# A change to a kernel

A Trainium2 kernel in raw Bass for eight cores. Each change is traced through the code before it is run; then its result is given, and at the end why.

## The inputs

From the reference program:

~~~python
D_MODEL = 1024
BATCH = 4
SEQ = 8192
DEPTH = 2
NORM_EPS = 1e-5
N_EVEN = (DEPTH + 1) // 2
N_ODD = DEPTH // 2
POOL_WINDOWS = (2, 4, 8, 16)
N_POOL_GROUPS = len(POOL_WINDOWS)
POOL_WIDTH = D_MODEL
POOL_GC = POOL_WIDTH // N_POOL_GROUPS
CONV_WIDTH = D_MODEL
CONV_K = 3
EVEN_WIDTH = POOL_WIDTH + CONV_WIDTH
EVEN_IN = POOL_WIDTH + 3 * CONV_WIDTH + EVEN_WIDTH
HEAD_DIM = 64
N_HEADS = D_MODEL // HEAD_DIM
N_KV_HEADS = 2
GROUP = N_HEADS // N_KV_HEADS
ATTN_WIDTH = N_HEADS * HEAD_DIM
KV_WIDTH = N_KV_HEADS * HEAD_DIM
ODD_IN = ATTN_WIDTH + 2 * KV_WIDTH + ATTN_WIDTH
WINDOW = 128
Q_BLOCK = 128
ROPE_THETA = 500000.0
ROT_DIMS = HEAD_DIM // 4
def setup_inputs(seed: int = 0) -> dict:
    key = jax.random.key(seed)
    ks = jax.random.split(key, 16)
    nrm = jax.random.normal
    f32 = jnp.float32
    x = nrm(ks[0], (BATCH, SEQ, D_MODEL), f32)
    positions = jnp.broadcast_to(jnp.arange(SEQ, dtype=jnp.int32), (BATCH, SEQ))
    norm_g = 1.0 + 0.02 * nrm(ks[1], (DEPTH, D_MODEL), f32)
    w_in_even = nrm(ks[2], (N_EVEN, D_MODEL, EVEN_IN), f32) * D_MODEL ** -0.5
    w_pool = nrm(ks[3], (N_EVEN, N_POOL_GROUPS, POOL_GC, POOL_GC), f32) * POOL_GC ** -0.5
    pool_scale = 1.0 + 0.02 * nrm(ks[4], (N_EVEN, POOL_WIDTH), f32)
    conv_w = nrm(ks[5], (N_EVEN, CONV_K, CONV_WIDTH), f32) * CONV_K ** -0.5
    w_out_even = nrm(ks[6], (N_EVEN, EVEN_WIDTH, D_MODEL), f32) * EVEN_WIDTH ** -0.5
    w_in_odd = nrm(ks[7], (N_ODD, D_MODEL, ODD_IN), f32) * D_MODEL ** -0.5
    b_in_odd = 0.02 * nrm(ks[8], (N_ODD, ODD_IN), f32)
    attn_sinks = nrm(ks[9], (N_ODD, N_HEADS), f32)
    w_out_odd = nrm(ks[10], (N_ODD, ATTN_WIDTH, D_MODEL), f32) * ATTN_WIDTH ** -0.5
    b_out_odd = 0.02 * nrm(ks[11], (N_ODD, D_MODEL), f32)
    final_norm_g = 1.0 + 0.02 * nrm(ks[12], (D_MODEL,), f32)
    return {"x": x, "positions": positions, "norm_g": norm_g,
            "w_in_even": w_in_even, "w_pool": w_pool, "pool_scale": pool_scale,
            "conv_w": conv_w, "w_out_even": w_out_even,
            "w_in_odd": w_in_odd, "b_in_odd": b_in_odd, "attn_sinks": attn_sinks,
            "w_out_odd": w_out_odd, "b_out_odd": b_out_odd,
            "final_norm_g": final_norm_g}
~~~

## The kernel

This version passes the check below. Parts that the changes do not touch are left out, as marked.

~~~python
from contextlib import ExitStack
import numpy as np
import concourse.bass as bass
import concourse.mybir as mybir
from concourse.bass_utils import run_bass_kernel_spmd
F32 = mybir.dt.float32
BF16 = mybir.dt.bfloat16
I32 = mybir.dt.int32
AF = mybir.ActivationFunctionType
ALU = mybir.AluOpType
AX = mybir.AxisListType
NCORES = 8
# ... lines 13 to 24 left out
TILE_BLOCKS = [list(range(4 * i, 4 * i + 4)) for i in range(7)] + [[28], [29, 30, 31, 32]]
# ... lines 26 to 29 left out
NT1 = 8
NB1 = 32
# ... lines 32 to 36 left out
C_BZ = 57
C_INVF = 65
C_NEG = 66
C_MHALF = 67
C_KV = 68
NCST = 70
R_BOUT = 0
R_FG = 1024
NROW = 2048
# ... lines 46 to 48 left out
W1_K, W1_V, W1_Q, W1_Z, W1_O = 0, 1, 2, 10, 18
class Signal:
# ... lines 51 to 58 left out
    def inc(self, key):
        self.n += self.step
        self.at[key] = self.n
        return self.sem, self.step
    def of(self, key):
# ... lines 64 to 78 stand in the diff
    + ["xk%d" % i for i in range(2)]
)
def layer0_steps():
    steps = []
    first = TILE_BLOCKS[0]
    for pair in (first[:2], first[2:], ["h"]):
        for what in ("n0s", "n0y", "n0T"):
            steps += [(what, 0, b) for b in pair]
    late = []
    for i, blocks in enumerate(TILE_BLOCKS):
# ... lines 89 to 97 left out
        rest = nxt[2:]
# ... lines 99 to 101 left out
        for st, b in enumerate(blocks):
# ... lines 103 to 107 left out
            if rest_T:
                steps.append(rest_T.pop(0))
            if st >= 2:
                steps.append(("n1T", i, blocks[st - 2]))
            if st >= 1:
                steps.append(("n1y", i, blocks[st - 1]))
        steps += rest_T
        late = [[("n1s", i, blocks[-1])] + ([("n1T", i, blocks[-2])] if len(blocks) > 1 else [])
                + [("n1y", i, blocks[-1])], [("n1T", i, blocks[-1])]]
        if not nxt:
            for part in late:
# ... lines 119 to 171 stand in the diff
            orders[eng].append((now + lag, no, (name, i, j)))
    return {eng: [step for _, _, step in sorted(steps)] for eng, steps in orders.items()}
def build():
    sig = {name: Signal() for name in COMPUTE}
    sig.update({name: Signal(16) for name in DMAS})
    bank_of = {}
    write_program(sig, bank_of)
    return write_program(sig, bank_of)
def custom_ap(ap, dims):
    return type(ap)(tensor=ap.tensor, offset=ap.offset, ap=dims)
def write_program(sig, bank_of):
    nc = bass.Bass("TRN2", target_bir_lowering=False)
    stack = ExitStack()
    for name, s in sig.items():
        s.bind(stack.enter_context(nc.semaphore("s_" + name)))
    mm = sig["mm"]
# ... lines 188 to 199 left out
    rowc_d = din("rowc", [128, NROW])
# ... lines 201 to 204 left out
    y1_d = nc.dram_tensor("y1d", [NB0, 128, 1024], BF16, kind="Internal").ap()
    q_d = nc.dram_tensor("qd", [2, 128, 8, 512], BF16, kind="Internal").ap()
    tab_d = nc.dram_tensor("tabd", [24, TL], F32, kind="Internal").ap()
    def sbuf(where, name, shape, dt):
        return where.enter_context(nc.sbuf_tensor(name, shape, dt))
# ... lines 210 to 216 stand in the diff
    frs = sbuf(stack, "frs", [128, 32], F32)
    a0 = ExitStack()
    we = sbuf(a0, "we", [128, 48, 1024], BF16)
# ... lines 220 to 226 left out
    SW = [sbuf(a0, "SW%d" % i, [128, 512], F32) for i in range(2)]
# ... lines 228 to 235 left out
    a1 = ExitStack()
    w1 = sbuf(a1, "w1", [128, 26, 1024], BF16)
    yL = sbuf(a1, "yL", [128, 2, 4, 8, 128], BF16)
    tq = sbuf(a1, "tq", [128, 2, 512], F32)
    tk = sbuf(a1, "tk", [32, 2, 512], F32)
    rt = sbuf(a1, "rt", [128, 4, 512], F32)
# ... lines 242 to 248 stand in the diff
    nm = sbuf(a1, "nm", [128, 2, 16], F32)
    dm = sbuf(a1, "dm", [128, 2, 16], F32)
    es = sbuf(a1, "es", [128, 2, 16], F32)
    mx = sbuf(a1, "mx", [128, 2, 4], F32)
    den = sbuf(a1, "den", [128, 4, 4], F32)
    P = sbuf(a1, "P", [128, 2, 2, 8, 128], BF16)
    PF = sbuf(a1, "PF", [128, 2, 8, 128], BF16)
    PU = sbuf(a1, "PU", [128, 2, 8, 128], BF16)
    PL = sbuf(a1, "PL", [128, 2, 8, 128], BF16)
# ... lines 258 to 269 stand in the diff
        return cst[:, i:i + 1]
    def we_chunk(kind, idx, part):
        if kind == "B":
            return we[:, 4 * idx + part, :]
        return we[:, 32 + 8 * part + idx, :]
# ... lines 275 to 280 left out
    order = [(s[0][1], s[2]) for s in l0 if s[0] in ("n0s", "n1s")]
    for no, who in enumerate(order):
# ... lines 283 to 290 left out
    def unit_free(i, k):
        no = unit_no(i, k) - 2
# ... lines 293 to 301 left out
    def layer0_done(e):
        for b in range(25, 33):
            e.wait_ge(*sig["hs%d" % (b % 8)].of(b))
        e.wait_ge(*sig["ys1"].of(31))
        e.wait_ge(*sig["ys0"].of(32))
        e.wait_ge(*sig["ybf"].of(("1", 32)))
        e.wait_ge(*sig["bmul"].of((LAST0, 7)))
        e.wait_ge(*sig["abig"].of(last_unit))
        e.wait_ge(*sig["wtail"].of(last_unit))
# ... lines 311 to 313 left out
    def _(e):
        e.dma_start(out=cst[:], in_=cst_d).then_inc(*sig["cstd"].inc(0))
        e.dma_start(out=SU[0][:, 0:264].bitcast(I32), in_=pos16).then_inc(*sig["posd"].inc(0))
        def load_x(b):
            if b != "h" and b >= 8:
                e.wait_ge(*sig["ybf"].of(("1", b - 8)))
                if b > 8:
                    e.wait_ge(*sig["hs%d" % (b % 8)].of(b - 8))
            if b == 7:
                e.wait_ge(*sig["ybf"].of(("0", "h")))
            e.dma_start(out=h[:, hslot[b], :], in_=x_ext[HIST + 128 * b:HIST + 128 * b + 128, :]).then_inc(
                *sig["x%d" % hslot[b]].inc(b))
        for b in TILE_BLOCKS[0]:
            load_x(b)
        e.dma_start(out=h[0:16, 7, :], in_=x_ext[0:16, :]).then_inc(*sig["xh"].inc(0))
# ... lines 329 to 334 stand in the diff
                e.wait_ge(*sig["resid"].of((0, b, 1)))
                e.dma_start(out=h1_d[128 * (b - 1):128 * b, :], in_=h[:, hslot[b], :]).then_inc(
                    *sig["hs%d" % hslot[b]].inc(b))
            if what == "n1T":
                e.wait_ge(*sig["y1d"].of(b))
                e.dma_start(out=y1_d[b], in_=y1s[:, b % 2, :]).then_inc(*sig["ys%d" % (b % 2)].inc(b))
            if (what, i, b) == ("unit",) + last_unit:
                e.wait_ge(*mm.of(("z",) + last_unit))
                e.dma_start(out=vec[:], in_=vec_d).then_inc(*sig["vecd"].inc(0))
# ... lines 344 to 346 left out
                for st in range(4):
                    e.wait_ge(*sig["ys%d" % ((1 + st) % 2)].of(1 + st))
                    e.dma_start(out=yL[:, 0, st, :, :].rearrange("p k t -> p (k t)"), in_=y1_d[1 + st]).then_inc(
# ... lines 350 to 382 left out
        for what, i, j in l1["SP"]:
# ... lines 384 to 426 left out
    def _(e):
# ... lines 428 to 447 left out
        def transposes(key, ends, src, banks):
            b = claim(banks, key, *ends)
            p = ps[:, b, :].bitcast(BF16)
            for kc in range(8):
                r = e.transpose(out=p[:, kc * 128:(kc + 1) * 128], in_=src[:, kc * 128:(kc + 1) * 128], identity=identb[:])
            r.then_inc(*mm.inc(key))
        e.wait_ge(*sig["ident"].of(0))
        for what, i, b in l0:
# ... lines 456 to 463 left out
            elif what in ("n0T", "n1T"):
                ly = what[1]
# ... lines 466 to 512 left out
            if what == "op":
                st = TILE_BLOCKS[i].index(b)
# ... lines 515 to 528 left out
        def proj1(key, w, src, n, ends):
            b = claim(proj_bank(), key, *ends)
            wk = w.rearrange("p (k n) -> p k n", k=8)
            for kc in range(8):
                r = e.matmul(out=ps[:, b, 0:n], lhsT=wk[:, kc, :], rhs=src(kc), start=kc == 0, stop=kc == 7)
            r.then_inc(*mm.inc(key))
        def y_tile(i):
            if i < 0:
                return lambda kc: yL[:, 1, 0, kc, :]
            return lambda kc: yL[:, i % 2, :, kc, :]
        arrived = set()
        for what, i, j in layer1_tensor_order():
            n = 128 if i < 0 else 512
            if what in "kqv" and i >= 0 and i not in arrived:
                arrived.add(i)
                for st in range(4):
                    e.wait_ge(*sig["yl%d" % (4 * (i % 2) + st)].of(4 * i + st))
            if what == "k":
                if i < 0:
                    e.wait_ge(*sig["wl2"].of("w1"))
                    e.wait_ge(*sig["yl4"].of(-1))
                proj1(("kl", i), w1[:, W1_K, :], y_tile(i), n, [("kcp", i)])
            if what == "q":
                if i == 0 and j in (0, 4):
                    e.wait_ge(*sig["wl%d" % (3 + j // 4)].of("w1"))
                proj1(("ql", i, j), w1[:, W1_Q + j, :], y_tile(i), n, [("rt", (i, j)) if j < 2 else ("qcp", (i, j))])
# ... lines 555 to 561 stand in the diff
                for st in range(1 if i < 0 else 4):
                    for kc in range(8):
                        lhs = yL[:, 1, 0, kc, :] if i < 0 else yL[:, i % 2, st, kc, :]
# ... lines 565 to 571 stand in the diff
                    e.wait_ge(*(sig["kcy"].of((t - 1, 0)) if t else sig["kad"].of(-1)))
                    e.wait_ge(*sig["kad"].of(t))
                pr = (4 * i + j) % 2
                b = claim([2 * pr, 2 * pr + 1], ("sc", i, j), ("pexp", (i, j)))
                for c2 in range(2):
# ... lines 577 to 587 stand in the diff
                    e.wait_ge(*sig["pu"].of((i, j // 2)))
                    e.wait_ge(*sig["pl"].of((i, j // 2)))
                if st == 0 and j == 0:
                    e.wait_ge(*sig["vd"].of(t))
                    e.wait_ge(*(sig["kcy"].of((t - 1, 1)) if t else sig["vd"].of(-1)))
                b = claim([5], ("pv", i, j), ("nrm", (i, j)))
                for c2 in range(2):
                    for kv in range(2):
                        hh = 4 * (j % 2) + 2 * c2 + kv
                        o = 128 * (2 * c2 + kv)
                        e.matmul(out=ps[:, b, o:o + 65], lhsT=PU[:, u, hh, :], rhs=vaug[:, t % 2, st, kv, :], start=True,
                                 stop=False)
# ... lines 600 to 605 stand in the diff
            if what == "op":
                if i == 0 and j == 0:
                    e.wait_ge(*sig["wl7"].of("w1"))
# ... lines 609 to 618 stand in the diff
        def act(out, in_, func, **kw):
            return e.activation(out=out, in_=in_, func=func, **kw)
        e.wait_ge(*sig["cstd"].of(0))
        e.wait_ge(*sig["ropd"].of("sin"))
        act(SU[0][:, 0:264], SW[0][:, 0:264], AF.Sin).then_inc(*sig["tsin"].inc("sin"))
        act(SU[1][:, 0:264], SW[0][:, 0:264], AF.Sin, scale=-1.0).then_inc(*sig["tsin"].inc("nsin"))
        e.wait_ge(*sig["ropd"].of("cos"))
        act(SW[1][:, 0:264], SZ[0][:, 0:264], AF.Sin).then_inc(*sig["tsin"].inc("cos"))
        e.wait_ge(*sig["tsin"].of("cos"))
# ... lines 628 to 630 left out
        for what, i, b in l0:
            if what in ("n0s", "n1s"):
                ly = what[1]
# ... lines 634 to 645 left out
            if what in ("n0y", "n1y"):
                ly = what[1]
# ... lines 648 to 651 left out
                act(ybuf[0:p, yslot[who], :], h[0:p, hslot[b], :], AF.Copy,
                    scale=rstd[0:p, int(ly), ncol(b):ncol(b) + 1]).then_inc(*sig["ybf"].inc(who))
            if what == "unit":
# ... lines 655 to 658 left out
                if i == 0:
# ... lines 660 to 669 left out
                    hb = bank_of[("hist",) + u]
# ... lines 671 to 677 left out
                if kind == "A":
# ... lines 679 to 682 left out
                    act(SZ[s][:, 0:n], ps[:, bank_of[("z",) + u], 0:n], AF.Silu).then_inc(*sig["silz"].inc(u))
                else:
                    e.wait_ge(*mm.of(("hc",) + u))
                    e.copy(out=SZ[s][:, 0:n], in_=ps[:, bank_of[("hc",) + u], 0:n]).then_inc(*sig["hcp"].inc(u))
                    e.wait_ge(*sig["cu"].of(u))
                    act(SZ[s][:, 0:n], SU[s][:, 2:2 + n], AF.Copy, scale=col(C_CW + 16 + idx)).then_inc(*sig["v0s"].inc(u))
                    e.wait_ge(*mm.of(("zb",) + u))
                    act(SW[s][:, 0:n], ps[:, bank_of[("zb",) + u], 0:n], AF.Silu).then_inc(*sig["silg"].inc(u))
        for what, i, j in l1["ACT"]:
            n = 128 if i < 0 else 512
            if what == "kc":
                e.wait_ge(*mm.of(("kl", i)))
                if i >= 0:
                    e.wait_ge(*sig["kad"].of(i - 1))
                act(Kc[:, 0:n], ps[:, bank_of[("kl", i)], 0:n], AF.Identity, bias=col(C_BK)).then_inc(*sig["kcp"].inc(i))
            if what == "qc":
                e.wait_ge(*mm.of(("ql", i, j)))
                if i >= 1:
# ... lines 701 to 717 stand in the diff
                    e.wait_ge(*mm.of(("pt", i - 2, j // 2)))
                b = bank_of[("sc", i, j)]
                for c2 in range(2):
                    for kv in range(2):
                        hh = 4 * (j % 2) + 2 * c2 + kv
                        r = act(P[:, i % 2, j // 2, hh, :], ps[:, b + c2, 128 * kv:128 * kv + 128], AF.Exp, scale=0.125,
                                bias=nm[:, i % 2, 4 * j + 2 * c2 + kv:4 * j + 2 * c2 + kv + 1])
                r.then_inc(*sig["pexp"].inc((i, j)))
                if j == 3:
                    e.wait_ge(*sig["dm"].of(i))
                    if i >= 2:
# ... lines 729 to 736 stand in the diff
            if what == "fs":
                e.wait_ge(*sig["resid"].of((1, i, 1)))
                if i >= 1:
# ... lines 740 to 749 stand in the diff
            return e.tensor_tensor(out=out, in0=a, in1=b, op=op)
        def stt(out, a, s, b, op0, op1):
# ... lines 752 to 759 stand in the diff
        def mark(ins, key=None):
            step[0] += 1
            k = key or step[0]
            ins.then_inc(*sig["ropd"].inc(k))
            e.wait_ge(*sig["ropd"].of(k))
        posi = SU[0][:, 0:264].bitcast(I32)
        ki = SU[1][:, 0:264].bitcast(I32)
        ang, tmp, cs = SZ[0][:, 0:264], SZ[1][:, 0:264], SW[0][:, 0:264]
# ... lines 768 to 780 left out
        for what, i, b in l0:
            if what in ("n0T", "n1T"):
                ly = what[1]
# ... lines 784 to 802 left out
            if what == "unit":
# ... lines 804 to 853 left out
                else:
                    e.wait_ge(*sig["hcp"].of(u))
                    e.wait_ge(*mm.of(("gc",) + u))
                    tt(SU[s][:, 2:2 + n], ps[:, bank_of[("gc",) + u], 0:n], SZ[s][:, 0:n], ALU.mult).then_inc(
                        *sig["cu"].inc(u))
                    e.wait_ge(*sig["cu"].of(u))
                    e.wait_ge(*sig["v0s"].of(u))
                    e.wait_ge(*sig["chead"].of(u))
                    stt(SZ[s][:, 0:n], SU[s][:, 1:1 + n], col(C_CW + 8 + idx), SZ[s][:, 0:n], ALU.mult, ALU.add).then_inc(
                        *sig["v1"].inc(u))
                    e.wait_ge(*sig["v1"].of(u))
                    stt(SZ[s][:, 0:n], SU[s][:, 0:n], col(C_CW + idx), SZ[s][:, 0:n], ALU.mult, ALU.add).then_inc(
                        *sig["v2"].inc(u))
                    e.wait_ge(*sig["silg"].of(u))
                    e.wait_ge(*mm.of(("gb",) + u))
                    tt(SW[s][:, 0:n], ps[:, bank_of[("gb",) + u], 0:n], SW[s][:, 0:n], ALU.mult).then_inc(*sig["gz"].inc(u))
            if what == "op":
                for nh in range(2):
                    e.wait_ge(*mm.of(("op", 0, b, nh)))
                    e.wait_ge(*sig["ybf"].of(("0", b)))
                    hv = h[:, hslot[b], 512 * nh:512 * nh + 512]
# ... lines 875 to 882 stand in the diff
        e.wait_ge(*sig["init1"].of("ns"))
        for what, i, j in l1["DVE"]:
            if what == "rt":
                ba = bank_of[("ql", i, j)]
# ... lines 887 to 892 left out
                stt(rt[:, 2 * j, :], ps[:, ba, :], col(C_BQ + j), tq[:, j, :], ALU.add, ALU.mult).then_inc(
                    *sig["rt"].inc((i, j, 0)))
                stt(rt[:, 2 * j + 1, :], ps[:, ba, :], col(C_BQ + j), tq[:, 1 - j, :], ALU.add, ALU.mult).then_inc(
                    *sig["rt"].inc((i, j)))
            if what == "kd":
                nb = 1 if i < 0 else 4
                e.wait_ge(*sig["kr"].of(i))
                if i >= 2:
                    e.wait_ge(*mm.of(("sc", 4 * (i - 2) + 3, 3)))
                    e.wait_ge(*sig["kcy"].of((i - 2, 0)))
                for kv in range(2):
                    dst = Kbd[:, 0, 0:1, kv, :] if i < 0 else Kbd[:, i % 2, 1:5, kv, :]
                    e.tensor_scalar(out=dst, in0=Kc[:, 0:128 * nb].rearrange("p (b t) -> p b t", b=nb),
                                    scalar1=col(C_KV + kv), scalar2=None, op0=ALU.mult).then_inc(
                        *sig["kad"].inc(i if kv else (i, "half")))
            if what == "vd":
# ... lines 909 to 912 left out
                else:
                    if i >= 2:
                        e.wait_ge(*mm.of(("pv", 4 * (i - 2) + 3, 3)))
                        e.wait_ge(*sig["kcy"].of((i - 2, 1)))
                    dst = vaug[:, i % 2, 1:5, :, 0:64]
# ... lines 918 to 982 stand in the diff
    def _(e):
        def load(no, key, dst, src):
            e.dma_start(out=dst, in_=src).then_inc(*sig["wl%d" % no].inc(key))
        def four(t, lo):
            return t[:, lo:lo + 4, :].rearrange("p c n -> p (c n)")
        def load0(no):
            if no < 8:
                load(no, 0, four(we, 4 * no), wB[no])
            elif no < 10:
                load(no, 0, four(we, 32 + 4 * (no - 8)), wut[no - 8])
            elif no == 10:
                load(no, 0, y1s[:, :, :].rearrange("p a b -> p (a b)"), wpl)
            elif no < 13:
                load(no, 0, four(we, 40 + 4 * (no - 11)), wzA[no - 11])
# ... lines 997 to 1016 stand in the diff
                ly = what[1]
                p = 16 if b == "h" else 128
                c = ncol(b)
                e.wait_ge(*sig["sq"].of((ly, b)))
                r = rstd[0:p, int(ly), c:c + 1]
                e.tensor_scalar(out=r, in0=ss[0:p, int(ly), c:c + 1], scalar1=EPS, scalar2=None, op0=ALU.add).then_inc(
                    *sig["rs0"].inc((ly, b)))
# ... lines 1024 to 1029 stand in the diff
                n = 128 * nblk(i)
                s = unit_no(i, b) % 2
                if i == 0:
                    while nload[0] < 17 and nload[0] < 4 + 2 * b:
                        load0(nload[0])
# ... lines 1035 to 1037 left out
                if i == 0 and b < 2:
                    for g in range(3):
                        e.wait_ge(*sig["tb%d" % g].of(0))
                if kind == "A":
                    e.wait_ge(*(sig["utail"].of((i - 1, b)) if i else sig["uhist"].of(u)))
                    e.tensor_copy(out=SU[s][:, 0:16], in_=ucar[:, idx, :]).then_inc(*sig["uhead"].inc(u))
                    e.wait_ge(*sig["uhead"].of(u))
                    e.wait_ge(*sig["ucp"].of(u))
# ... lines 1046 to 1069 left out
        for what, i, j in l1["POOL"]:
            if what == "kr":
# ... lines 1072 to 1079 left out
                e.tensor_tensor(out=XP[:, 0:n], in0=XP[:, 0:n], in1=tk[:, 1, 0:n], op=ALU.mult).then_inc(*sig["kb"].inc(i))
                e.wait_ge(*sig["kb"].of(i))
                e.tensor_tensor(out=kr, in0=kr, in1=XP[:, 0:n], op=ALU.add).then_inc(*sig["kr"].inc(i))
            if what == "kcy" and 0 <= i < NT1 - 1:
                e.wait_ge(*sig["kad"].of(i))
                e.wait_ge(*sig["vd"].of(i))
                if i >= 1:
                    e.wait_ge(*mm.of(("sc", 4 * (i - 1), 3)))
                    e.wait_ge(*mm.of(("pv", 4 * (i - 1), 3)))
# ... lines 1089 to 1091 left out
            if what == "qa":
                e.wait_ge(*sig["rt"].of((i, 1)))
                for p in range(2):
                    if i >= 1:
                        e.wait_ge(*sig["qd%d" % p].of(i - 1))
# ... lines 1097 to 1138 stand in the diff
    sub = w[:, cols]
    return np.ascontiguousarray(sub.reshape(8, 128, len(cols)).transpose(1, 0, 2).reshape(128, 8 * len(cols)))
def prepare(inputs):
# ... lines 1142 to 1170 left out
    cst = np.zeros((128, NCST), f)
# ... lines 1172 to 1183 left out
    rowc = np.zeros((128, NROW), f)
# ... lines 1185 to 1227 left out
~~~

## The check

Each version is built for the chip and then run in the instruction-level simulator with its race detector on. The run must end, and the outputs must be finite and agree with the reference within bounds. A version can fail by a data race, a semaphore race, a deadlock, NaN or inf, wrong values, a read of memory that it has not written, or a refusal by the build. The simulator fills memory that was never written with NaN and refuses most reads of bytes that still belong to an earlier tile.

## Change 1, to the kernel above

~~~diff
--- before.py
+++ after.py
@@ -64,15 +64,15 @@
         return self.sem, self.at.get(key, 1)
 COMPUTE = (
     "mm",
-    "sq", "ybf", "foldS", "uhist", "hhist", "ucp", "silz", "hcp", "v0s", "silg", "tsin", "kcp", "qcp", "zb", "th", "pexp",
-    "es", "pf", "fsq", "fsc",
-    "ident", "masku", "ropd", "foldV", "whist", "chist", "yTd", "y1d", "scan", "pcor", "pool", "abig", "cu", "v1", "v2",
-    "gz", "resid", "init1", "hbz", "neg", "cmb", "mx", "nm", "dm", "pu", "den", "rcp", "nrm", "gate", "rt", "vd", "kad",
+    "sq", "ybf", "foldS", "uhist", "hhist", "ucp", "silz", "hcp", "v0s", "silg", "tsin", "kcp", "qcp", "zs", "pexp",
+    "es", "pf", "fsq",
+    "ident", "ropd", "foldV", "whist", "chist", "yTd", "y1d", "scan", "pcor", "pool", "abig", "cu", "v1", "v2",
+    "gz", "resid", "init1", "neg", "cmb", "mx", "nm", "dm", "den", "rcp", "nrm", "gate", "rt", "vd", "kad",
     "idf", "mtri", "rs0", "rs", "uhead", "utail", "wtail", "chead", "ctail", "bmul", "ka", "kb", "kr", "kcy", "qad",
-    "pl", "bias", "zm", "zg", "fin",
+    "pu", "pl", "bout", "fsc", "fin",
 )
 DMAS = (
-    ["cstd", "pcd", "rowd", "vecd", "posd", "xh"] + ["tb%d" % i for i in range(3)] + ["x%d" % i for i in range(8)]
+    ["cstd", "pcd", "rowd", "vecd", "fgd", "posd", "xh"] + ["tb%d" % i for i in range(3)] + ["x%d" % i for i in range(8)]
     + ["wl%d" % i for i in range(15)] + ["hs%d" % i for i in range(8)] + ["ys%d" % i for i in range(2)]
     + ["yl%d" % i for i in range(8)] + ["tq%d" % i for i in range(2)] + ["tk%d" % i for i in range(2)]
     + ["qd%d" % i for i in range(8)] + ["qr%d" % i for i in range(2)]
@@ -119,53 +119,62 @@
                 steps += part
     return steps
 def layer1_tensor_order():
-    fill = [("z", 0, c) for c in range(4, 8)]
-    for i in range(1, NT1):
-        fill += [("k", i, 0), ("q", i, 0), ("q", i, 1), ("v", i, 0)]
-        fill += [("q", i, j) for j in range(2, 8)] + [("z", i, c) for c in range(8)]
     order = [("k", -1, 0), ("v", -1, 0)] + [("q", 0, j) for j in range(6)] + [("k", 0, 0), ("v", 0, 0)]
-    order += [("q", 0, j) for j in range(6, 8)] + [("z", 0, c) for c in range(4)]
-    for n in range(NB1 + 2):
-        a, b, c = (m if 0 <= m < NB1 else None for m in (n, n - 1, n - 2))
-        period = [("sc", a, 0), ("fa", c, 0), ("fill", 0, 0), ("pt", b, 0), ("fill", 0, 0), ("sc", a, 1), ("op", c, 0),
-                  ("pt", b, 1), ("fill", 0, 0), ("pv", b, 0), ("sc", a, 2), ("op", c, 1), ("pv", b, 1), ("fill", 0, 0),
-                  ("sc", a, 3), ("pv", b, 2)] + [("fill", 0, 0)] * (n % 4 < 2) + [("pv", b, 3)]
+    order += [("q", 0, j) for j in range(6, 8)] + [("z", 0, c) for c in range(8)]
+    for n in range(NB1 + 3):
+        t = n // 4 + 1
+        if t >= NT1:
+            fill = []
+        elif n % 2:
+            fill = [("z", t, 2 * (n % 4 - 1) + c) for c in range(4)]
+        else:
+            fill = [("q", t, j) for j in range(3, 8)] if n % 4 else [("k", t, 0), ("q", t, 0), ("q", t, 1), ("v", t, 0),
+                                                                  ("q", t, 2)]
+        b, c, d = n - 1, n - 2, n - 3
+        if n % 2:
+            period = [("sv", n, 0), ("pt", b, 0), ("op", d, 1), ("sv", n, 1), ("fill", 0, 0), ("fa", c, 0), ("fill", 0, 0),
+                      ("pt", b, 1), ("fill", 0, 0), ("fill", 0, 0), ("sv", n, 2), ("op", c, 0), ("sv", n, 3)]
+        else:
+            period = [("sv", n, 0), ("pt", b, 0), ("op", d, 1), ("fill", 0, 0), ("sv", n, 1), ("fill", 0, 0), ("fa", c, 0),
+                      ("fill", 0, 0), ("sv", n, 2), ("pt", b, 1), ("fill", 0, 0), ("sv", n, 3), ("op", c, 0), ("fill", 0, 0)]
         for what, m, j in period:
             if what == "fill":
                 order += [fill.pop(0)] if fill else []
-            elif m is not None:
+            elif what == "sv" or 0 <= m < NB1:
                 order.append((what, m, j))
     return order
-STEP_US = {"sc": 0.45, "pt": 0.5, "pv": 0.25, "fa": 0.5, "op": 1.75, "k": 1.75, "q": 1.75, "z": 1.75, "v": 1.85}
+def values_of(n, j):
+    m, y = (n - 2, j + 2) if j < 2 else (n - 1, j - 2)
+    return (m, y) if 0 <= m < NB1 else None
+STEP_US = {"sv": 0.75, "pt": 0.5, "fa": 0.5, "op": 1.95, "k": 1.75, "q": 1.75, "z": 1.75, "v": 1.85}
 AFTER = {
     "k": [("ACT", "kc", 0.1), ("SP", "kx", 0.8), ("POOL", "kr", 3.0), ("DVE", "kd", 8.0)],
     "q": [("DVE", "rt", 0.1), ("ACT", "qc", 0.1), ("POOL", "qa", 1.7), ("SP", "qd", 1.5)],
     "v": [("DVE", "vd", 0.1)],
-    "z": [("ACT", "zt", 0.1), ("POOL", "zm", 1.6)],
-    "sc": [("DVE", "cm", 0.1), ("ACT", "ex", 2.0), ("POOL", "hb", 0.1)],
-    "pt": [("DVE", "pu", 0.1), ("ACT", "pf", 1.0), ("POOL", "pl", 2.2)],
-    "pv": [("DVE", "nr", 0.1)],
+    "z": [("ACT", "zs", 0.1)],
+    "sv": [("DVE", "sv", 0.1), ("ACT", "ex", 2.9)],
+    "pt": [("ACT", "pf", 0.1), ("POOL", "pl", 1.3)],
     "fa": [("DVE", "ga", 0.1)],
-    "op": [("DVE", "rs", 0.1), ("ACT", "fs", 1.0), ("POOL", "fr", 2.4), ("ACT", "fn", 6.0), ("POOL", "ff", 7.2),
-           ("SP", "st", 10.0), ("SP", "hl", 14.0)],
+    "op": [("DVE", "rs", 0.1), ("ACT", "fs", 1.0), ("POOL", "ff", 2.6), ("SP", "st", 6.8), ("SP", "hl", 10.0)],
 }
 def layer1_orders():
     orders = {"ACT": [], "DVE": [], "POOL": [], "SP": []}
     now = 0.0
     for no, (what, i, j) in enumerate(layer1_tensor_order()):
-        if what == "sc" and j == 0:
+        if what == "sv" and j == 0 and i < NB1:
             if i % 4 == 0:
                 orders["SP"].append((now, no, ("tab", i // 4 + 1, 0)))
             if i % 4 == 1:
                 orders["POOL"].append((now, no, ("kcy", i // 4, 0)))
                 orders["SP"].append((now, no, ("yl", i // 4 + 2, 0)))
             if i == 0:
+                orders["POOL"].append((now, no, ("bo", 0, 0)))
                 orders["SP"].append((now, no, ("hl", -1, 0)))
         now += STEP_US[what]
         for eng, name, lag in AFTER[what]:
-            if name in ("hb",) and j:
+            if j == 0 and name in ("fs", "ff", "st", "hl"):
                 continue
-            if j == 0 and name in ("fs", "fr", "fn", "ff", "st", "hl"):
+            if name == "ex" and i >= NB1:
                 continue
             if name == "rt" and j >= 2 or name == "qc" and j < 2 or name == "qa" and j != 1 or name == "qd" and j == 0:
                 continue
@@ -210,7 +219,6 @@
     cst = sbuf(stack, "cstt", [128, NCST], F32)
     identb = sbuf(stack, "identb", [128, 128], BF16)
     msk = sbuf(stack, "msk", [128, 128], F32)
-    masku = sbuf(stack, "masku", [128, 128], BF16)
     ss = sbuf(stack, "ss", [128, 2, NB0 + 1], F32)
     rstd = sbuf(stack, "rstd", [128, 2, NB0 + 1], F32)
     fss = sbuf(stack, "fss", [128, 32], F32)
@@ -242,7 +250,6 @@
     qs = sbuf(a1, "qs", [128, 8, 512], BF16)
     Kc = sbuf(a1, "Kc", [128, 512], F32)
     vec = sbuf(a1, "vect", [128, NVEC], F32)
-    hbz = sbuf(a1, "hbz", [128, 8], F32)
     Kbd = sbuf(a1, "Kbd", [128, 2, 5, 2, 128], BF16)
     XP = sbuf(a1, "XP", [32, 512], F32)
     vaug = sbuf(a1, "vaug", [128, 2, 5, 2, 65], BF16)
@@ -258,12 +265,14 @@
     qT = sbuf(a1, "qT", [128, 2, 8, 512], BF16)
     attn = sbuf(a1, "attn", [128, 2, 1024], BF16)
     junk = sbuf(a1, "junk", [128, 1024], BF16)
-    zb = sbuf(a1, "zb", [128, 2, 512], F32)
-    th = sbuf(a1, "th", [128, 2, 512], F32)
-    zg = sbuf(a1, "zg", [128, 2, 8, 512], BF16)
+    zg = sbuf(a1, "zg", [128, 3, 8, 512], BF16)
+    bo = sbuf(a1, "bo", [128, 1024], BF16)
+    ones = sbuf(a1, "ones", [128, 128], BF16)
     ag = sbuf(a1, "ag", [128, 3, 8, 128], BF16)
     h1 = sbuf(a1, "h1", [128, 5, 1024], F32)
-    rowc = sbuf(a1, "rowct", [128, NROW], F32)
+    fgr = sbuf(a1, "fgr", [128, 1024], F32)
+    brest = zg[:, 2, 0:4, :].rearrange("p c t -> p (c t)").bitcast(F32)
+    bpart = zg[:, 2, 4:6, :].rearrange("p c t -> p (c t)")
     a1.close()
     ps = stack.enter_context(nc.psum_tensor("ps", [128, 8, 512], F32))
     def col(i):
@@ -329,6 +338,8 @@
         e.dma_start(out=pcorr[:], in_=pcorr_d).then_inc(*sig["pcd"].inc(0))
         for what, i, b in l0:
             if what == "unit" and b == 3 and i + 1 < NT0:
+                if i == 0:
+                    e.wait_ge(*mm.of(("gb", 0, 3)))
                 for nb in TILE_BLOCKS[i + 1]:
                     load_x(nb)
             if what == "n1y" and b >= 1:
@@ -555,7 +566,7 @@
             if what == "z":
                 if i == 0 and j in (0, 4):
                     e.wait_ge(*sig["wl%d" % (5 + j // 4)].of("w1"))
-                proj1(("zl", i, j), w1[:, W1_Z + j, :], y_tile(i), n, [("th", (i, j))])
+                proj1(("zl", i, j), w1[:, W1_Z + j, :], y_tile(i), n, [("zs", (i, j))])
             if what == "v":
                 b = claim(proj_bank(), ("vl", i), ("vd", i))
                 wv = w1[:, W1_V, :].rearrange("p (k n) -> p k n", k=8)
@@ -565,7 +576,7 @@
                         r = e.matmul(out=ps[:, b, 128 * st:128 * st + 128], lhsT=lhs, rhs=wv[:, kc, :], start=kc == 0,
                                      stop=kc == 7)
                 r.then_inc(*mm.inc(("vl", i)))
-            if what == "sc":
+            if what == "sv" and i < NB1:
                 t, st = divmod(i, 4)
                 if st == 0 and j == 0:
                     e.wait_ge(*sig["qr%d" % (t % 2)].of(t))
@@ -577,11 +588,8 @@
                     r = e.matmul(out=ps[:, b + c2, :], lhsT=qT[:, t % 2, 2 * j + c2, 128 * st:128 * st + 128],
                                  rhs=Kbd[:, t % 2, st:st + 2, :, :].rearrange("p a b t -> p (a b t)"), start=True, stop=True)
                 r.then_inc(*mm.inc(("sc", i, j)))
-            if what == "pt":
-                e.wait_ge(*sig["pexp"].of((i, 2 * j + 1)))
-                transposes(("pt", i, j), [("pu", (i, j)), ("pf", (i, j))],
-                           P[:, i % 2, j, :, :].rearrange("p h t -> p (h t)"), [4])
-            if what == "pv":
+            if what == "sv" and values_of(i, j):
+                i, j = values_of(i, j)
                 t, st = divmod(i, 4)
                 u = j // 2
                 if j % 2 == 0:
@@ -600,6 +608,10 @@
                         r = e.matmul(out=ps[:, b, o:o + 65], lhsT=PL[:, u, hh, :], rhs=vaug[:, t % 2, st + 1, kv, :],
                                      start=False, stop=True)
                 r.then_inc(*mm.inc(("pv", i, j)))
+            if what == "pt":
+                e.wait_ge(*sig["pexp"].of((i, 2 * j + 1)))
+                transposes(("pt", i, j), [("pf", (i, j))],
+                           P[:, i % 2, j, :, :].rearrange("p h t -> p (h t)"), [4])
             if what == "fa":
                 e.wait_ge(*sig["nrm"].of((i, 3)))
                 transposes(("aT", i), [("gate", i)], attn[:, i % 2, :], [5])
@@ -609,10 +621,14 @@
                     e.wait_ge(*sig["wl8"].of("w1"))
                 if j == 0:
                     e.wait_ge(*sig["gate"].of(i))
+                    if i == 0:
+                        for part in range(3):
+                            e.wait_ge(*sig["bout"].of(("row", part)))
                 b = claim(proj_bank(), ("op", 1, i, j), ("resid", (1, i, j)))
+                e.matmul(out=ps[:, b, :], lhsT=ones[0:65, :], rhs=bo[0:65, 512 * j:512 * j + 512], start=True, stop=False)
                 for kc in range(8):
                     r = e.matmul(out=ps[:, b, :], lhsT=ag[:, i % 3, kc, :], rhs=w1[:, W1_O + kc, 512 * j:512 * j + 512],
-                                 start=kc == 0, stop=kc == 7)
+                                 start=False, stop=kc == 7)
                 r.then_inc(*mm.inc(("op", 1, i, j)))
     @block.scalar
     def _(e):
@@ -701,17 +717,16 @@
                     e.wait_ge(*sig["qd%d" % j].of(i - 1))
                 act(qs[:, j, :], ps[:, bank_of[("ql", i, j)], :], AF.Identity, bias=col(C_BQ + j)).then_inc(
                     *sig["qcp"].inc((i, j)))
-            if what == "zt":
-                s = (8 * i + j) % 2
+            if what == "zs":
                 if i == 0 and j == 0:
                     layer0_done(e)
-                    e.wait_ge(*sig["hbz"].of(0))
-                if i or j >= 2:
-                    e.wait_ge(*sig["zg"].of((i, j - 2) if j >= 2 else (i - 1, j + 6)))
+                if i == 2 and j == 0:
+                    e.wait_ge(*sig["bout"].of(("row", 2)))
+                if i >= 3 and j == 0:
+                    e.wait_ge(*sig["gate"].of(4 * (i - 3) + 3))
                 e.wait_ge(*mm.of(("zl", i, j)))
-                z = ps[:, bank_of[("zl", i, j)], :]
-                act(zb[:, s, :], z, AF.Identity, scale=0.5, bias=hbz[:, j:j + 1]).then_inc(*sig["zb"].inc((i, j)))
-                act(th[:, s, :], z, AF.Tanh, scale=0.5, bias=hbz[:, j:j + 1]).then_inc(*sig["th"].inc((i, j)))
+                act(zg[:, i % 3, j, :], ps[:, bank_of[("zl", i, j)], :], AF.Silu, bias=col(C_BZ + j)).then_inc(
+                    *sig["zs"].inc((i, j)))
             if what == "ex":
                 e.wait_ge(*sig["nm"].of((i, j)))
                 if i >= 2 and j % 2 == 0:
@@ -729,8 +744,9 @@
                         e.wait_ge(*sig["den"].of((i - 2, 3)))
                     act(es[:, i % 2, :], dm[:, i % 2, :], AF.Exp).then_inc(*sig["es"].inc(i))
             if what == "pf":
-                e.wait_ge(*sig["pu"].of((i, j)))
+                e.wait_ge(*mm.of(("pt", i, j)))
                 if i >= 1:
+                    e.wait_ge(*sig["pu"].of((i - 1, j)))
                     e.wait_ge(*sig["pl"].of((i - 1, j)))
                 e.copy(out=PF[:, j, :, :].rearrange("p h t -> p (h t)"),
                        in_=ps[:, bank_of[("pt", i, j)], :].bitcast(BF16)).then_inc(*sig["pf"].inc((i, j)))
@@ -740,10 +756,6 @@
                     e.wait_ge(*sig["fsq"].of(i - 1))
                 act(junk[:], h1[:, i % 5, :], AF.Square, scale=1.0 / 32, accum_out=fss[:, i:i + 1]).then_inc(
                     *sig["fsq"].inc(i))
-            if what == "fn":
-                e.wait_ge(*sig["rs"].of(("f", i)))
-                hv = h1[:, i % 5, :]
-                act(hv, hv, AF.Copy, scale=frs[:, i:i + 1]).then_inc(*sig["fsc"].inc(i))
     @block.vector
     def _(e):
         def tt(out, a, b, op):
@@ -752,8 +764,7 @@
             return e.scalar_tensor_tensor(out=out, in0=a, scalar=s, in1=b, op0=op0, op1=op1)
         e.wait_ge(*sig["idf"].of(1))
         e.tensor_copy(out=identb[:], in_=SW[1][:, 0:128]).then_inc(*sig["ident"].inc(0))
-        e.wait_ge(*sig["mtri"].of(0))
-        e.tensor_copy(out=masku[:], in_=SW[1][:, 128:256]).then_inc(*sig["masku"].inc(0))
+        e.wait_ge(*sig["mtri"].of("msk"))
         e.wait_ge(*sig["cstd"].of(0))
         e.wait_ge(*sig["posd"].of(0))
         step = [0]
@@ -875,8 +886,6 @@
                     tt(hv, ps[:, bank_of[("op", 0, b, nh)], :], hv, ALU.add).then_inc(*sig["resid"].inc((0, b, nh)))
         e.wait_ge(*mm.of(("op", 0, 32, 1)))
         e.memset(vaug[:, :, :, :, 64:65], 1.0).then_inc(*sig["init1"].inc("vo"))
-        e.tensor_scalar(out=hbz[:], in0=cst[:, C_BZ:C_BZ + 8], scalar1=0.5, scalar2=None, op0=ALU.mult).then_inc(
-            *sig["hbz"].inc(0))
         nsink = vec[:, V_NSINK:V_NSINK + 16]
         e.wait_ge(*sig["vecd"].of(0))
         e.tensor_scalar(out=nsink, in0=nsink, scalar1=-1.0, scalar2=None, op0=ALU.mult).then_inc(*sig["init1"].inc("ns"))
@@ -918,65 +927,65 @@
                 tt(dst, ps[:, bank_of[("vl", i)], 0:128 * nb].rearrange("p (b k d) -> p b k d", b=nb, k=2),
                    vec[:, V_BV:V_BV + 128].rearrange("p (k d) -> p k d", k=2).unsqueeze(1).to_broadcast([128, nb, 2, 64]),
                    ALU.add).then_inc(*sig["vd"].inc(i))
-            if what == "cm":
-                b = bank_of[("sc", i, j)]
-                pair = ps[:, b:b + 2, :].rearrange("p c (a k t) -> p c a k t", a=2, k=2)
-                old, new = pair[:, :, 0, :, :], pair[:, :, 1, :, :]
-                e.wait_ge(*mm.of(("sc", i, j)))
-                if i == 0:
-                    e.tensor_scalar(out=old, in0=old, scalar1=col(C_NEG), scalar2=None, op0=ALU.add).then_inc(
-                        *sig["neg"].inc(j))
-                    e.wait_ge(*sig["neg"].of(j))
-                e.copy_predicated(out=old, mask=msk[:].bitcast(I32).unsqueeze(1).unsqueeze(1).to_broadcast([128, 2, 2, 128]),
-                                  data=new).then_inc(*sig["cmb"].inc((i, j)))
-                e.wait_ge(*sig["cmb"].of((i, j)))
-                e.tensor_reduce(out=mx[:, j % 2, :], in_=old, axis=AX.X, op=ALU.max).then_inc(*sig["mx"].inc((i, j)))
-                e.wait_ge(*sig["mx"].of((i, j)))
-                if i >= 2 and j == 0:
-                    e.wait_ge(*sig["es"].of(i - 2))
-                stt(nm[:, i % 2, 4 * j:4 * j + 4], mx[:, j % 2, :], -0.125, nsink[:, 4 * j:4 * j + 4],
-                    ALU.mult, ALU.min).then_inc(*sig["nm"].inc((i, j)))
-                if j == 3:
+            if what == "sv":
+                val = values_of(i, j)
+                if i < NB1:
+                    b = bank_of[("sc", i, j)]
+                    pair = ps[:, b:b + 2, :].rearrange("p c (a k t) -> p c a k t", a=2, k=2)
+                    old, new = pair[:, :, 0, :, :], pair[:, :, 1, :, :]
+                    e.wait_ge(*mm.of(("sc", i, j)))
+                    if i == 0:
+                        e.tensor_scalar(out=old, in0=old, scalar1=col(C_NEG), scalar2=None, op0=ALU.add).then_inc(
+                            *sig["neg"].inc(j))
+                        e.wait_ge(*sig["neg"].of(j))
+                    e.copy_predicated(out=old, mask=msk[:].bitcast(I32).unsqueeze(1).unsqueeze(1).to_broadcast(
+                        [128, 2, 2, 128]), data=new).then_inc(*sig["cmb"].inc((i, j)))
+                if val:
+                    m, y = val
+                    pv = ps[:, bank_of[("pv",) + val], :].rearrange("p (h d) -> p h d", h=4)
+                    sm = den[:, y, :]
+                    if y == 0:
+                        e.wait_ge(*sig["es"].of(m))
+                    e.wait_ge(*mm.of(("pv",) + val))
+                    if m:
+                        e.wait_ge(*sig["nrm"].of((m - 1, y)))
+                    tt(sm.unsqueeze(2), pv[:, :, 64:65], es[:, m % 2, 4 * y:4 * y + 4].unsqueeze(2), ALU.add).then_inc(
+                        *sig["den"].inc(val))
+                if i < NB1:
+                    e.wait_ge(*sig["cmb"].of((i, j)))
+                    e.tensor_reduce(out=mx[:, j % 2, :], in_=old, axis=AX.X, op=ALU.max).then_inc(*sig["mx"].inc((i, j)))
+                if val:
+                    e.wait_ge(*sig["den"].of(val))
+                    e.reciprocal(out=sm, in_=sm).then_inc(*sig["rcp"].inc(val))
+                if i < NB1:
+                    e.wait_ge(*sig["mx"].of((i, j)))
+                    if i >= 2 and j == 0:
+                        e.wait_ge(*sig["es"].of(i - 2))
+                    stt(nm[:, i % 2, 4 * j:4 * j + 4], mx[:, j % 2, :], -0.125, nsink[:, 4 * j:4 * j + 4],
+                        ALU.mult, ALU.min).then_inc(*sig["nm"].inc((i, j)))
+                if val:
+                    e.wait_ge(*sig["rcp"].of(val))
+                    if val == (0, 0):
+                        layer0_done(e)
+                    if m >= 2 and y == 0:
+                        e.wait_ge(*mm.of(("aT", m - 2)))
+                    tt(attn[:, m % 2, 256 * y:256 * y + 256].rearrange("p (h d) -> p h d", h=4), pv[:, :, 0:64],
+                       sm.unsqueeze(2).to_broadcast([128, 4, 64]), ALU.mult).then_inc(*sig["nrm"].inc(val))
+                if i < NB1 and j == 3:
                     e.wait_ge(*sig["nm"].of((i, 3)))
                     tt(dm[:, i % 2, :], nm[:, i % 2, :], nsink, ALU.subtract).then_inc(*sig["dm"].inc(i))
-            if what == "pu":
-                e.wait_ge(*mm.of(("pt", i, j)))
-                if i >= 1:
-                    e.wait_ge(*mm.of(("pv", i - 1, 2 * j + 1)))
-                tt(PU[:, j, :, :], ps[:, bank_of[("pt", i, j)], :].bitcast(BF16).rearrange("p (h t) -> p h t", h=8),
-                   masku[:].unsqueeze(1).to_broadcast([128, 8, 128]), ALU.mult).then_inc(*sig["pu"].inc((i, j)))
-            if what == "nr":
-                pv = ps[:, bank_of[("pv", i, j)], :].rearrange("p (h d) -> p h d", h=4)
-                k = (i, j)
-                if j == 0:
-                    e.wait_ge(*sig["es"].of(i))
-                e.wait_ge(*mm.of(("pv",) + k))
-                sm = den[:, j, :]
-                if i:
-                    e.wait_ge(*sig["nrm"].of((i - 1, j)))
-                tt(sm.unsqueeze(2), pv[:, :, 64:65], es[:, i % 2, 4 * j:4 * j + 4].unsqueeze(2), ALU.add).then_inc(
-                    *sig["den"].inc(k))
-                e.wait_ge(*sig["den"].of(k))
-                e.reciprocal(out=sm, in_=sm).then_inc(*sig["rcp"].inc(k))
-                e.wait_ge(*sig["rcp"].of(k))
-                if i == 0 and j == 0:
-                    e.wait_ge(*sig["zb"].of((0, 0)))
-                if i >= 2 and j == 0:
-                    e.wait_ge(*mm.of(("aT", i - 2)))
-                tt(attn[:, i % 2, 256 * j:256 * j + 256].rearrange("p (h d) -> p h d", h=4), pv[:, :, 0:64],
-                   sm.unsqueeze(2).to_broadcast([128, 4, 64]), ALU.mult).then_inc(*sig["nrm"].inc(k))
             if what == "ga":
                 t, st = divmod(i, 4)
                 e.wait_ge(*mm.of(("aT", i)))
-                e.wait_ge(*sig["zg"].of((t, 7)))
+                e.wait_ge(*sig["zs"].of((t, 7)))
                 if i >= 3:
                     e.wait_ge(*mm.of(("op", 1, i - 3, 1)))
                 tt(ag[:, i % 3, :, :], ps[:, bank_of[("aT", i)], :].bitcast(BF16).rearrange("p (k t) -> p k t", k=8),
-                   zg[:, t % 2, :, 128 * st:128 * st + 128], ALU.mult).then_inc(*sig["gate"].inc(i))
+                   zg[:, t % 3, :, 128 * st:128 * st + 128], ALU.mult).then_inc(*sig["gate"].inc(i))
             if what == "rs":
                 e.wait_ge(*mm.of(("op", 1, i, j)))
                 if j == 0:
-                    e.wait_ge(*sig["bias"].of(i))
+                    e.wait_ge(*sig["x%d" % (i % 5)].of(("1", i)))
                 hv = h1[:, i % 5, 512 * j:512 * j + 512]
                 tt(hv, ps[:, bank_of[("op", 1, i, j)], :], hv, ALU.add).then_inc(*sig["resid"].inc((1, i, j)))
     @block.gpsimd
@@ -997,20 +1006,18 @@
             elif no < 17:
                 q = (2, 3, 0, 1)[no - 13]
                 load((13, 14, 0, 1)[q], "wo%d" % q, four(wo, 4 * q), woe[q])
-        load0(0)
-        load0(1)
         e.wait_ge(*sig["cstd"].of(0))
         e.memset(SW[1][:, 0:128], 0.0).then_inc(*sig["idf"].inc(0))
         e.wait_ge(*sig["idf"].of(0))
         e.affine_select(out=SW[1][:, 0:128], in_=SW[1][:, 0:128], pattern=[[-1, 128]], compare_op=ALU.not_equal, fill=1.0,
                         base=0, channel_multiplier=1).then_inc(*sig["idf"].inc(1))
         e.memset(msk[:], 1.0).then_inc(*sig["mtri"].inc("one"))
-        e.memset(SW[1][:, 128:256], 1.0).then_inc(*sig["mtri"].inc("ones"))
-        e.wait_ge(*sig["mtri"].of("ones"))
+        e.wait_ge(*sig["mtri"].of("one"))
         e.affine_select(out=msk[:], in_=msk[:], pattern=[[-1, 128]], compare_op=ALU.is_ge, fill=0.0, base=0,
                         channel_multiplier=1).then_inc(*sig["mtri"].inc("msk"))
-        e.affine_select(out=SW[1][:, 128:256], in_=SW[1][:, 128:256], pattern=[[-1, 128]], compare_op=ALU.is_gt, fill=0.0,
-                        base=0, channel_multiplier=1).then_inc(*sig["mtri"].inc(0))
+        e.wait_ge(*sig["x0"].of(0))
+        e.wait_ge(*sig["x1"].of(1))
+        load0(0)
         nload = [2]
         for what, i, b in l0:
             if what in ("n0s", "n1s"):
@@ -1024,6 +1031,8 @@
                 e.wait_ge(*sig["rs0"].of((ly, b)))
                 e.tensor_tensor(out=r, in0=r, in1=cst[0:p, C_MHALF:C_MHALF + 1], op=ALU.pow).then_inc(
                     *sig["rs"].inc((ly, b)))
+                if ly == "0" and b == 3:
+                    load0(1)
             if what == "unit":
                 kind, idx = UNITS[b]
                 u = (i, b)
@@ -1097,42 +1106,46 @@
                     a, c = ((0, 2), (3, 1))[p]
                     e.tensor_tensor(out=qs[:, p, :], in0=rt[:, a, :], in1=rt[:, c, :],
                                     op=(ALU.subtract, ALU.add)[p]).then_inc(*sig["qad"].inc((i, p)))
-            if what == "zm":
-                s = (8 * i + j) % 2
-                if i == 0 and j == 0:
-                    layer0_done(e)
-                    e.dma_start(out=rowc[:], in_=rowc_d).then_inc(*sig["rowd"].inc(0))
-                if i >= 2 and j == 0:
-                    e.wait_ge(*sig["gate"].of(4 * (i - 2) + 3))
-                e.wait_ge(*sig["zb"].of((i, j)))
-                e.wait_ge(*sig["th"].of((i, j)))
-                e.tensor_tensor(out=th[:, s, :], in0=th[:, s, :], in1=zb[:, s, :], op=ALU.mult).then_inc(
-                    *sig["zm"].inc((i, j)))
-                e.wait_ge(*sig["zm"].of((i, j)))
-                e.tensor_tensor(out=zg[:, i % 2, j, :], in0=th[:, s, :], in1=zb[:, s, :], op=ALU.add).then_inc(
-                    *sig["zg"].inc((i, j)))
-            if what == "hb":
-                e.wait_ge(*sig["x%d" % (i % 5)].of(("1", i)))
-                e.wait_ge(*sig["rowd"].of(0))
-                e.tensor_tensor(out=h1[:, i % 5, :], in0=h1[:, i % 5, :], in1=rowc[:, R_BOUT:R_BOUT + 1024],
-                                op=ALU.add).then_inc(*sig["bias"].inc(i))
+            if what == "bo":
+                layer0_done(e)
+                e.dma_start(out=brest, in_=rowc_d[:, R_BOUT:R_BOUT + 1024]).then_inc(*sig["rowd"].inc("b"))
+                e.dma_start(out=fgr[:], in_=rowc_d[:, R_FG:R_FG + 1024]).then_inc(*sig["fgd"].inc(0))
+                e.memset(bo[:], 0.0).then_inc(*sig["bout"].inc("zero"))
+                e.memset(ones[:], 1.0).then_inc(*sig["bout"].inc("ones"))
+                e.wait_ge(*sig["bout"].of("ones"))
+                e.wait_ge(*sig["rowd"].of("b"))
+                for part in range(3):
+                    if part:
+                        e.tensor_tensor(out=brest, in0=brest, in1=bpart, op=ALU.subtract).then_inc(
+                            *sig["bout"].inc(("rest", part)))
+                        e.wait_ge(*sig["bout"].of(("rest", part)))
+                    e.tensor_copy(out=bpart, in_=brest).then_inc(*sig["bout"].inc(("part", part)))
+                    e.wait_ge(*sig["bout"].of(("part", part)))
+                    r = 32 * part
+                    e.tensor_copy(out=bo[r:r + 1, :], in_=bpart[r:r + 1, :]).then_inc(*sig["bout"].inc(("row", part)))
+                    e.wait_ge(*sig["bout"].of(("row", part)))
             if what == "pl":
                 e.wait_ge(*sig["pf"].of((i, j)))
                 if i >= 1:
                     e.wait_ge(*mm.of(("pv", i - 1, 2 * j + 1)))
+                e.affine_select(out=PU[:, j, :, :], in_=PF[:, j, :, :], pattern=[[0, 8], [-1, 128]], compare_op=ALU.is_gt,
+                                fill=0.0, base=0, channel_multiplier=1).then_inc(*sig["pu"].inc((i, j)))
                 e.affine_select(out=PL[:, j, :, :], in_=PF[:, j, :, :], pattern=[[0, 8], [1, 128]], compare_op=ALU.is_ge,
                                 fill=0.0, base=0, channel_multiplier=-1).then_inc(*sig["pl"].inc((i, j)))
-            if what == "fr":
+            if what == "ff":
                 e.wait_ge(*sig["fsq"].of(i))
                 e.tensor_scalar(out=frs[:, i:i + 1], in0=fss[:, i:i + 1], scalar1=EPS, scalar2=None, op0=ALU.add).then_inc(
                     *sig["rs0"].inc(("f", i)))
                 e.wait_ge(*sig["rs0"].of(("f", i)))
                 e.tensor_tensor(out=frs[:, i:i + 1], in0=frs[:, i:i + 1], in1=col(C_MHALF), op=ALU.pow).then_inc(
                     *sig["rs"].inc(("f", i)))
-            if what == "ff":
+                e.wait_ge(*sig["rs"].of(("f", i)))
+                hv = h1[:, i % 5, :]
+                e.tensor_scalar(out=hv, in0=hv, scalar1=frs[:, i:i + 1], scalar2=None, op0=ALU.mult).then_inc(
+                    *sig["fsc"].inc(i))
                 e.wait_ge(*sig["fsc"].of(i))
-                e.tensor_tensor(out=h1[:, i % 5, :], in0=h1[:, i % 5, :], in1=rowc[:, R_FG:R_FG + 1024], op=ALU.mult).then_inc(
-                    *sig["fin"].inc(i))
+                e.wait_ge(*sig["fgd"].of(0))
+                e.tensor_tensor(out=hv, in0=hv, in1=fgr[:], op=ALU.mult).then_inc(*sig["fin"].inc(i))
     stack.close()
     return nc
 def _blk(w, cols):
~~~

### Trace

1. The hunks in diff order.
 - Signal list: drops `masku, hbz, zb, th, bias, zm, zg`; adds `zs`, `bout`, `fgd`.
 - Step order: `sc` and `pv` merge into `sv`; new periods, `values_of`, `STEP_US`, `AFTER`.
 - Buffers: `masku`, `hbz`, `zb`, `th`, `rowc` go; `zg` has 3 slots; `bo`, `ones`, `fgr` arrive; `brest`/`bpart` alias `zg` slot 2.
 - SP: `x` loads of tile 1 wait for `("gb", 0, 3)`.
 - TensorE: `sv` issues scores then values; `pt` ends only in `pf`; `op` gains a bias matmul from `ones`/`bo`.
 - ACT: `zs` writes `zg` by Silu; `pf` waits on `pt`; `fn` goes.
 - DVE: `sv` interleaves score and value work; `pu` leaves.
 - Pool: weight loads 0 and 1 move; `bo` step; `pu` by `affine_select`; `ff` does the final norm.

2. Space. `zb` and `th` free 8192 bytes and `zg` grows by 8192. `bo` and `ones` add 2048 + 256, `fgr` is 4096 smaller than `rowc`, and `masku` and `hbz` free 288. The total shrinks.

3. The bias path. `brest` is 4·512 bf16 = 1024 F32 and `bpart` 2·512 bf16 = 1024. Rows 0, 32 and 64 of `bo` get the successive bf16 parts, the other rows come from the memset to 0, and `ones[0:65]` sums them over K = 65. TensorE waits for all three `("row", part)`. Can `zs` of tile 2 overwrite the scratch? ACT waits `("row", 2)` at `i == 2 and j == 0`, so that closes. `layer0_done(e)` heads the step on Pool.

4. Mask on Pool. `PU` keeps p − t > 0, as `masku` did. It reads `PF` in SBUF, which GpSimd may do. `pf` waits `pu` and `pl` of (i−1, j), and Pool waits `("pv", i - 1, 2 * j + 1)` before either write. TensorE waits both signals. This closes.

5. `mtri`: key "one" is count 1 and "msk" count 2; DVE waits "msk". Nothing else visible reads `SW[1][:, 128:256]` as a mask. Loads 0 and 1 wait only for `x0`, `x1` and the rstd of block 3, none of which needs weights. The SP wait on `("gb", 0, 3)` depends on left-out step lines (whether a tile 1 norm stands before unit 3), so nothing is concluded there.

6. `values_of`: n=1 gives None, None, (0,0), (0,1); n=2 gives (0,2), (0,3), (1,0), (1,1); n=32 gives (30,2), (30,3), (31,0), (31,1); n=33 gives (31,2), (31,3); n=34 none. Every value step occurs once. Fills: 5 in even periods, 4 in odd ones, each list emptied. `fa` of c = n−2 follows `sv(n,1)`, which issues `pv(c,3)`.

7. Are the per-engine orders consistent with TensorE's order? Each engine's list is sorted by `now + lag`. ACT gets `ex` at 2.9 after its `sv`, and `pf` at 0.1 after its `pt`. A middle odd period, n=29, ends `sv(29,2)`, `op(27,0)`, `sv(29,3)`. Take the end of `sv(29,2)` as T. `op` ends T+1.95, `sv(29,3)` T+2.7, `sv(30,0)` T+3.45, `pt(29,0)` T+3.95. `ex(29,2)` sits at T+2.9 and `pf(29,0)` at T+4.05. The exponential comes first.

8. The first trips. At n=1, c = n−2 = −1, and `elif what == "sv" or 0 <= m < NB1:` drops `op(-1,0)`. The four z fills all stand before `sv(1,2)`. So TensorE has `sv(1,2)`, `sv(1,3)`, then for n=2 `sv(2,0)`, `pt(1,0)`. With `sv(1,2)` ending at T: `sv(1,3)` ends T+0.75, `sv(2,0)` T+1.5, `pt(1,0)` T+2.0. Then `pf(1,0)` is keyed T+2.1 and `ex(1,2)` T+2.9. No printed `continue` removes either. ACT therefore executes `pf(1,0)` before `ex(1,2)`.

9. Does that inversion close a cycle?
 - `pf(1,0)` begins with `e.wait_ge(*mm.of(("pt", i, j)))`, so ACT's stream stops until `pt(1,0)` has been done.
 - TensorE issues `pt(1,0)` after `sv(2,0)`.
 - `sv(2,0)` has pr = (8+0)%2 = 0 and claims banks 0 and 1. Their previous owner is `sc(1,2)`, pr = (4+2)%2 = 0, claimed with end `("pexp", (1, 2))`.
 - `claim`'s body is left out, but its end arguments name what frees a bank, and no other printed line keeps `sc(2,0)` off scores that ACT has still to read. So TensorE waits for `pexp(1,2)`.
 - `pexp(1,2)` is incremented by `ex(1,2)`, behind `pf(1,0)` on ACT.
 
 ACT waits for `pt(1,0)`, TensorE for `pexp(1,2)`. The Trainium skill gives each engine its own instruction stream, and states that TensorE's reordering pulls only LDWEIGHTS ahead while matmuls stay in program order, and that ScalarE's queue is strict FIFO. Neither can step around the other.

10. Could another engine break it? DVE can supply `nm(1,2)`, but `ex(1,2)` still cannot issue. At n=0 to n=1, a fill of 1.75 after `sv(0,3)` keeps `ex(0,2)` and `ex(0,3)` ahead of `pf(0,0)`. From n=3 on, `op(c,0)` separates the last two `sv` steps of an odd period. n=33 has no `ex`. Only the n=1 to n=2 edge inverts.

11. Remaining places, briefly. DVE's `sv` pairs each dependent step with its wait (`cmb`, `den`, `mx`, `rcp`). `zg` slot reuse waits `gate(4(i-3)+3)`. `ff` waits `rs`, `fsc` and `fgd` in turn. No fault appears there.

12. Weighing: the cycle of step 9 follows from constants of the step tables, not from real timing, so every schedule meets it at the second block of layer 1, before any layer 1 output is stored. The one unseen support is `claim`; if it did not wait, the same place would be a PSUM race. The forecast is a run that stops with TensorE and ACT waiting on each other.

Verdict before the run: it deadlocks (chance of passing: 5 in 100).

### Result

The version deadlocked.

~~~text
DeadlockException: Deadlock detected!
simulate(): machine quiescent with 5 timeline(s) still parked — deadlock:
  Core 0: ACT waits for PE, PE waits for ACT.
  Core 0: ACT is stuck at I-13646 (EventSemaphore, just before kernel.py:751): s_mm (Sem100) is 638 and must be >= 641. PE I-7406 (Matmult, kernel.py:588) would add 1, but comes 3 instructions after I-7403, where PE is stuck; 520 more instructions would add to it.
  Core 0: PE is stuck at I-7403 (EventSemaphore, just before kernel.py:588): s_pexp (Sem115) is 6 and must be >= 7. ACT I-13654 (Activation, kernel.py:636) would add 1, but comes 8 instructions after I-13646, where ACT is stuck; 121 more instructions would add to it.
  Core 0: PL is stuck at I-21538 (EventSemaphore, just before kernel.py:1131): s_pf (Sem117) is 2 and must be >= 3. ACT I-13649 (TensorCopy, kernel.py:751) would add 1, but comes 3 instructions after I-13646, where ACT is stuck; 61 more instructions would add to it.
  Core 0: SP is stuck at I-382 (EventSemaphore, just before kernel.py:425): s_qcp (Sem113) is 7 and must be >= 8. ACT I-13664 (Activation, kernel.py:636) would add 1, but comes 18 instructions after I-13646, where ACT is stuck; 40 more instructions would add to it.
  Core 0: DVE is stuck at I-17623 (EventSemaphore, just before kernel.py:941): s_mm (Sem100) is 638 and must be >= 639. PE I-7406 (Matmult, kernel.py:588) would add 1, but comes 3 instructions after I-7403, where PE is stuck; 520 more instructions would add to it.
~~~

## Trying a fix

Steps 8 and 9 found it: ACT stands in pf(1,0) at s_mm 638 of 641, PE before sc(2,0) at s_pexp 6 of 7. The 2.9 lag must drop below 2.1. Separately, v(t) precedes pv(4t-5,3), on which vd(t) waits; v must move past sv(4t-3,1).

~~~diff
--- before.py
+++ after.py
@@ -129,6 +129,6 @@
             fill = [("z", t, 2 * (n % 4 - 1) + c) for c in range(4)]
         else:
-            fill = [("q", t, j) for j in range(3, 8)] if n % 4 else [("k", t, 0), ("q", t, 0), ("q", t, 1), ("v", t, 0),
-                                                                  ("q", t, 2)]
+            fill = [("v", t, 0)] + [("q", t, j) for j in range(4, 8)] if n % 4 else [("k", t, 0)] + [
+                ("q", t, j) for j in range(4)]
         b, c, d = n - 1, n - 2, n - 3
         if n % 2:
@@ -153,5 +153,5 @@
     "v": [("DVE", "vd", 0.1)],
     "z": [("ACT", "zs", 0.1)],
-    "sv": [("DVE", "sv", 0.1), ("ACT", "ex", 2.9)],
+    "sv": [("DVE", "sv", 0.1), ("ACT", "ex", 2.0)],
     "pt": [("ACT", "pf", 0.1), ("POOL", "pl", 1.3)],
     "fa": [("DVE", "ga", 0.1)],
~~~

ex(1,2) now sorts at T+2.0, before pf(1,0) at T+2.1. From tile 2 on, vd(t) would have stopped DVE in period 4t-4 for values issued in period 4t-3; v now stands in period 4t-2, still ahead of its reader in period 4t+1. Both even fill lists keep five entries, and no buffer grows. The risk is the unseen waits of SP and claim, or a race in layer 1 that the deadlock hid. Chance of passing: 80 in 100.

The patched version passed the check.

The pass confirms the two hunks together; the patched version was not run on a chip. They cure the cycle and give up no buffer, though `v(1)` moves too, while `vd` waits for values only when `i >= 2`. No run showed the `vd` fault or tested either hunk alone. The first rests on a 0.1 gap between estimates, so a changed `STEP_US` or `AFTER` entry can invert the steps again.

## Why change 1 failed

The rule that decides it comes from the Trainium skill's pages on PSUM and TensorE: ScalarE's queue is strict FIFO and TensorE's matmuls stay in program order, so a sorted order that contradicts a wait is never repaired at run time. Before the change `ex` had a lag of 2.0, and a fill stood between `sc(1,2)` and `sc(1,3)`.

The second fault is read from the code, since no run reached it. A DVE step that waits for a TensorE step must not stand ahead of DVE work which TensorE needs first. `vd(2)` waits for `pv(3,3)`, issued at `sv(5,1)`, yet the change put `v(2)` in period 4, so `vd(2)` stood ahead of DVE's `sv(4,3)`. Before the change `v(2)` fell in period 5 and `pv(3,3)` ended period 4.

A chip would hang too (not run).

The trace in hindsight. The forecast was right. Steps 8 and 9 decided it, and the message confirms both waits.

Step 5, "wait only for `x0`, `x1` and the rstd of block 3", is false. Load 0 also stands behind Pool's waits on `cstd`, `idf` and `mtri`; none of them needs weights.

Step 10, "Only the n=1 to n=2 edge inverts", is false. With step 7's own times, `sv(29,3)` ends at T+2.7, so `ex(29,3)` sorts at T+5.6, behind `pf(29,0)` at T+4.05. That one closes no cycle, because `pt(29,0)` stands before `sv(30,1)`, which needs `ex(29,3)`.

Step 11 passed over `vd`, whose wait for the values of tile i−2 did not fit the new place of `v`.

Step 9 rested on the left-out `claim`; PE's wait on `s_pexp` settles it. Step 5's open `("gb", 0, 3)` wait did not stop the run.

To carry over. When steps are sorted onto engine queues by estimated lags, compute the keys at the first and last trips where steps are dropped, and check that the step which frees a bank sorts ahead of any step on its engine that waits for work issued after that bank's next claim. When a change delays one kind of step by a period, recheck every wait on it.
